# A change to a kernel

A Trainium2 kernel in Tile for eight cores. Each change is traced through the code before it is run; then its result is given, and at the end why.

## The inputs

From the reference program:

~~~python
D_MODEL = 1024
BATCH = 1
SEQ = 1024
DEPTH = 1
CHUNK = 64
D_MIX = D_MODEL
HEAD_DIM = 64
D_RWKV = D_MIX // 2
D_SB = D_MIX - D_RWKV
H_RWKV = D_RWKV // HEAD_DIM
H_SB = D_SB // HEAD_DIM
DECAY_LORA = 64
ICLR_LORA = 64
GATE_LORA = 128
VRES_LORA = 32
C_RWKV = 3 * D_RWKV + DECAY_LORA + ICLR_LORA + GATE_LORA
C_IN = C_RWKV + 3 * D_SB
SB_BLOCK = 128
N_EXPERTS = 32
TOP_K = 4
D_FF_EXPERT = D_MODEL
SWIGLU_ALPHA = 1.702
SWIGLU_LIMIT = 7.0
MOE_BLOCK = 128
NORM_EPS = 1e-6
GN_EPS = 1e-5 * HEAD_DIM
L2_EPS = 1e-12
kernel_name = 'hybrid_rwkv7_stickbreak_moe_adaln'
~~~

The reference program's inputs, by name, type and shape, before any split over the cores:

~~~text
x: bfloat16 [1, 1024, 1024]
c: bfloat16 [1, 1024]
norm1_g: bfloat16 [1, 1024]
norm2_g: bfloat16 [1, 1024]
ada_w: bfloat16 [1, 1024, 6144]
ada_b: bfloat16 [1, 6144]
w_in: bfloat16 [1, 1024, 3328]
shift_mu: bfloat16 [1, 1792]
decay_w0: bfloat16 [1, 512]
decay_up: bfloat16 [1, 64, 512]
iclr_a0: bfloat16 [1, 512]
iclr_up: bfloat16 [1, 64, 512]
gate_up: bfloat16 [1, 128, 512]
k_k: bfloat16 [1, 512]
k_a: bfloat16 [1, 512]
r_k: bfloat16 [1, 8, 64]
lnx_w: bfloat16 [1, 512]
lnx_b: bfloat16 [1, 512]
vres_down: bfloat16 [0, 512, 32]
vres_up: bfloat16 [0, 32, 512]
vres_b: bfloat16 [0, 512]
q_norm_g: bfloat16 [1, 64]
k_norm_g: bfloat16 [1, 64]
sb_out_g: bfloat16 [1, 512]
w_out: bfloat16 [1, 1024, 1024]
router_w: bfloat16 [1, 1024, 32]
router_b: bfloat16 [1, 32]
exp_w1: bfloat16 [1, 32, 1024, 2048]
exp_b1: bfloat16 [1, 32, 2048]
exp_w2: bfloat16 [1, 32, 1024, 1024]
exp_b2: bfloat16 [1, 32, 1024]
~~~

## The kernel

This version passes the check below. Parts that the changes do not touch are left out, as marked.

~~~python
import math
from contextlib import ExitStack
import concourse.bass as bass
import concourse.tile as tile
from concourse import mybir
BF = mybir.dt.bfloat16
F32 = mybir.dt.float32
F32R = mybir.dt.float32r
U32 = mybir.dt.uint32
I32 = mybir.dt.int32
ACT = mybir.ActivationFunctionType
ALU = mybir.AluOpType
AX = mybir.AxisListType
ALL8 = ("core_a", "core_b", "hbm")
GROUPS = [list(range(8))]
S_DEC = math.exp(-0.5)
CAP = 256
NB = CAP // 128
OVERFLOW = True
DBG = None
def input_shard_spec():
    return {
# ... lines 23 to 40 left out
def kernel(tc, ins, outs):
    nc = tc.nc
    pid = nc.partition_id()
    V, A, P, T, SY = nc.vector, nc.scalar, nc.gpsimd, nc.tensor, nc.sync
    es = ExitStack()
    def dbg(name, ap):
        if DBG is not None and name in DBG:
            SY.dma_start(DBG[name], ap)
    with es:
        pers = es.enter_context(tc.sbuf_pool(name="pers", bufs=1))
        dram = es.enter_context(tc.tile_pool(name="dram", bufs=1, space=bass.MemoryType.DRAM))
        def pt(shape, dt, name):
            return pers.tile(shape, dt, name=name)
        identf = pt([128, 128], F32, "identf")
        V.memset(identf[:], 0.0)
        P.affine_select(out=identf[:], in_=identf[:], compare_op=ALU.not_equal, fill=1.0, base=0,
                        pattern=[[-1, 128]], channel_multiplier=1)
        ident = pt([128, 128], BF, "ident")
# ... lines 59 to 76 left out
        P.affine_select(out=mask_ki[:, 0, :], in_=mask_ki[:, 0, :], compare_op=ALU.is_gt, fill=0.0, base=0,
                        pattern=[[1, 128]], channel_multiplier=-1)
        P.affine_select(out=mask_ki[:, 1, :], in_=mask_ki[:, 1, :], compare_op=ALU.is_ge, fill=0.0, base=0,
                        pattern=[[1, 128]], channel_multiplier=-1)
# ... lines 81 to 84 left out
        Hd = dram.tile([1024 + CAP, 1024], BF, name="Hd")
        part = [dram.tile([1024 + CAP, 512], BF, name=f"part{h}") for h in range(2)]
        modd = dram.tile([48, 128], F32, name="modd")
# ... lines 88 to 90 left out
        vr = pers.tile([33, 128], BF, name="vr")
# ... lines 92 to 94 left out
        SY.dma_start(vr[14:22, :], ins["norm1_g"][0, :].rearrange("(a b) -> a b", b=128))
        mu = ins["shift_mu"]
        A.dma_start(vr[22:23, 0:64], mu[0:1, bass.ds(pid * 64, 64)])
        A.dma_start(vr[23:24, 0:64], mu[0:1, bass.ds(pid * 64 + 512, 64)])
        for i, nm in enumerate(("decay_w0", "iclr_a0", "k_k", "k_a")):
            A.dma_start(vr[24 + i:25 + i, 0:64], ins[nm][0:1, :])
        A.dma_start(vr[28:29, 0:64], ins["r_k"][0, 0:1, :])
        A.dma_start(vr[29:30, 0:64], mu[0:1, bass.ds(pid * 64 + 1024, 64)])
        A.dma_start(vr[30:32, :], mu[0, 1536:1792].rearrange("(a b) -> a b", b=128))
        A.dma_start(vr[32:33, 0:64], ins["q_norm_g"][0:1, :])
        A.dma_start(vr[32:33, 64:128], ins["k_norm_g"][0:1, :])
        cols = pt([128, 33], F32, "cols")
        modall = pt([128, 8, 6], F32, "modall")
        modf = modall[:].rearrange("p a b -> p (a b)")
        zvb = zq.tile([128, 1025], F32, name="zvb")
        zc = zq.tile([128, 1025], F32, name="zc")
        zg = zq.tile([128, 1025], F32, name="zg")
        zr = zq.tile([128, 513], F32, name="zr")
        zk = zq.tile([128, 513], F32, name="zk")
        ze = zq.tile([128, 1024], F32, name="ze")
        bcol = pt([128, 5], F32, "bcol")
        with tc.sbuf_pool(name="pA", bufs=1) as pA, tc.psum_pool(name="psA", bufs=1) as psA:
            wada = pA.tile([128, 8, 768], BF, name="wada")
            for kt in range(0, 8, 4):
                SY.dma_start(wada[:, kt:kt + 4, :], ins["ada_w"][0, kt * 128:(kt + 4) * 128, :].rearrange("(t p) f -> p t f", p=128))
            w = pA.tile([128, 8, 640], BF, name="w")
            win = ins["w_in"][0].rearrange("(t p) c -> p t c", p=128)
            for off, dst in ((0, 0), (512, 64), (1024, 128), (2816, 192), (1792, 512), (2304, 576)):
                A.dma_start(w[:, :, dst:dst + 64], win[:, :, bass.ds(pid * 64 + off, 64)])
            A.dma_start(w[:, :, 256:512], win[:, :, 1536:1792])
            xr = ins["x"][0]
            xtok = pA.tile([128, 8, 1024], BF, name="xtok")
            for t in range(8):
                SY.dma_start(xtok[:, t, :], xr[t * 128:(t + 1) * 128, :])
            pv = psA.tile([128, 34], BF, name="pv", tag="m1")
            T.transpose(pv[:, 0:33], vr[:], ident[0:33, 0:33])
            V.tensor_copy(cols[:], pv[:, 0:33])
            V.tensor_copy(cols[64:128, 22:29], cols[0:64, 22:29])
            sc = pA.tile([128, 8], F32, name="sc")
            A.activation(sc[:], cols[:, 0:8], ACT.Sigmoid)
            V.tensor_tensor(sc[:], sc[:], cols[:, 0:8], op=ALU.mult)
            sc2 = pA.tile([128, 8, 2], BF, name="sc2")
            V.tensor_copy(sc2[:, :, 0], sc[:])
            V.tensor_tensor(sc2[:, :, 1], sc[:], sc2[:, :, 0], op=ALU.subtract)
            pm = psA.tile([128, 6, 2], F32, name="pm", tag="m1")
# ... lines 140 to 142 left out
            pms = pA.tile([128, 6, 2], F32, name="pms")
            V.tensor_copy(pms[:], pm[:])
            mine = pA.tile([128, 6], F32, name="mine")
            V.tensor_tensor(mine[:], pms[:, :, 0], pms[:, :, 1], op=ALU.add)
            V.tensor_tensor(mine[:], mine[:], cols[:, 8:14], op=ALU.add)
            with tc.collective(replica_groups=GROUPS, shared_outs=[modall[:]], sems=1) as cc:
                (recv,) = cc.sems
                n = cc.remote_dma_broadcast_einops(modall[:], mine[:], remote_sem=recv, repeat="R p f -> S p R f")
                cc.wait_inc(recv, n, acquire=[modall[:]])
            g1 = pA.tile([128, 8], F32, name="g1")
            V.tensor_scalar(g1[:], modf[:, 8:16], 1.0, None, op0=ALU.add)
            V.tensor_tensor(g1[:], g1[:], cols[:, 14:22], op=ALU.mult)
            sh2 = pA.tile([128, 8, 2], BF, name="sh2")
            V.tensor_copy(sh2[:, :, 0], modf[:, 0:8])
            V.tensor_tensor(sh2[:, :, 1], modf[:, 0:8], sh2[:, :, 0], op=ALU.subtract)
            ssq = pA.tile([128, 8], F32, name="ssq")
            junk = pA.tile([128, 1024], BF, name="junk")
            xT = pA.tile([128, 8, 1024], F32R, name="xT")
            for t in range(8):
                A.activation(junk[:], xtok[:, t, :], ACT.Square, accum_out=ssq[:, t:t + 1])
            for t in range(8):
                px = psA.tile([128, 8, 128], BF, name="px", tag="px", bufs=2)
# ... lines 165 to 170 left out
            rs = pA.tile([128, 8], F32, name="rs")
            A.activation(rs[:], ssq[:], ACT.Ln, bias=eps6[:], scale=1.0 / 1024)
            A.activation(rs[:], rs[:], ACT.Exp, scale=-0.5)
            rbc = pA.tile([128, 1024], F32, name="rbc")
            dg = pA.tile([128, 8, 128], F32R, name="dg")
            for t in range(8):
                P.tensor_scalar(dg[:, t, :], identf[:], rs[:, t:t + 1], None, op0=ALU.mult)
            for h in range(2):
                pr = psA.tile([128, 512], F32, name="pr", tag="m2")
                T.matmul(pr[:], onesr[:], dg[:, h * 4:(h + 1) * 4, :].rearrange("p a b -> p (a b)"), start=True, stop=True)
                A.copy(rbc[:, h * 512:(h + 1) * 512], pr[:])
            wr = pA.tile([128, 8, 640], F32R, name="wr")
# ... lines 183 to 187 left out
            pb = psA.tile([128, 5, 2], F32, name="pb", tag="m1")
            for ct in range(5):
                for kt in range(8):
                    T.matmul(pb[:, ct, :], w[:, kt, ct * 128:(ct + 1) * 128], sh2[:, kt, :], start=kt == 0, stop=kt == 7)
            pbs = pA.tile([128, 5, 2], F32, name="pbs")
            V.tensor_copy(pbs[:], pb[:])
            V.tensor_tensor(bcol[:], pbs[:, :, 0], pbs[:, :, 1], op=ALU.add)
            for ct in (2, 4, 0, 3, 1):
                pz = [psA.tile([128, 512], F32, name=f"pz{h}", tag="pz", bufs=4) for h in range(2)]
                for h in range(2):
                    for kt in range(8):
                        T.matmul(pz[h][:], wr[:, kt, ct * 128:(ct + 1) * 128], xT[:, kt, h * 512:(h + 1) * 512], start=kt == 0, stop=kt == 7)
# ... lines 200 to 214 left out
            pmt = psA.tile([48, 128], F32, name="pmt", tag="m2")
            T.transpose(pmt[:], modf, identf[:])
            mrow = pA.tile([48, 128], F32, name="mrow")
# ... lines 218 to 220 left out
        def load_w1(e, t):
            for kt in range(0, 8, 2):
                SY.dma_start(t[:, kt:kt + 2, :], ins["exp_w1"][0, e, kt * 128:(kt + 2) * 128, :].rearrange("(t p) f -> p t f", p=128))
        def load_w2(e, t):
            for kt in range(0, 8, 4):
                SY.dma_start(t[:, kt:kt + 4, :], ins["exp_w2"][0, e, kt * 128:(kt + 4) * 128, :].rearrange("(t p) f -> p t f", p=128))
        wR0 = es.enter_context(tc.sbuf_pool(name="wR0", bufs=1, side="right"))
        w1s, w2s = [None] * 3, [None] * 2
        w1s[0] = wR0.tile([128, 8, 2048], BF, name="w1a")
        wo = zp.tile([128, 8, 1024], BF, name="wo")
        SY.dma_start(wo[0:64, :, :], ins["w_out"][0, 0:512, :].rearrange("(r p) f -> p r f", p=64))
        SY.dma_start(wo[64:128, :, :], ins["w_out"][0, 512:1024, :].rearrange("(r p) f -> p r f", p=64))
        load_w1(0, w1s[0])
        zpad = zp.tile([128, 1024], BF, name="zpad")
        P.memset(zpad[:], 0.0)
        for h in range(2):
            P.dma_start(part[h][:].rearrange("(a p) f -> p a f", p=128), zpad[:, 0:512].rearrange("p (o f) -> p o f", o=1).to_broadcast([128, 8 + NB, 512]))
        P.dma_start(Hd[1024:1024 + CAP, :].rearrange("(a p) f -> p a f", p=128), zpad[:].rearrange("p (o f) -> p o f", o=1).to_broadcast([128, NB, 1024]))
        yT = zq.tile([128, 8, 128], BF, name="yT")
        yrecv = zp.tile([128, 8, 128], BF, name="yrecv")
        with ExitStack() as eb:
            pB = eb.enter_context(tc.sbuf_pool(name="pB", bufs=1))
            psB = eb.enter_context(tc.psum_pool(name="psB", bufs=1))
            class ps:
                @staticmethod
                def tile(shape, dt, name, tag="a", bufs=4):
                    t = psB.tile([128, 512 if dt == F32 else 1024], dt, name=name, tag=tag, bufs=bufs)
                    n = math.prod(shape[1:])
                    ap = t[0:shape[0], 0:n]
                    if len(shape) == 3:
                        ap = ap.rearrange("p (a b) -> p a b", b=shape[2])
                    elif len(shape) == 4:
                        ap = ap.rearrange("p (a b c) -> p a b c", b=shape[2], c=shape[3])
                    return ap
            lw = pB.tile([128, 64], F32, name="lw")
            lb = pB.tile([128, 64], F32, name="lb")
            og = pB.tile([128, 64], F32, name="og")
            rowb = pB.tile([128, 3, 64], BF, name="rowb")
# ... lines 259 to 263 left out
            lup = pB.tile([128, 64], BF, name="lup")
            A.dma_start(lup[0:64, :], ins["decay_up"][0])
            A.dma_start(lup[64:128, :], ins["iclr_up"][0])
            gup = pB.tile([128, 64], BF, name="gup")
            A.dma_start(gup[:], ins["gate_up"][0])
            omc = pB.tile([128, 5], F32, name="omc")
            muc = pB.tile([128, 5], F32, name="muc")
# ... lines 271 to 273 left out
            bs = pB.tile([128, 2], F32, name="bs")
# ... lines 275 to 278 left out
            def shift(out, z, n, i, bias):
                u = pB.tile([128, 1024], F32, name="u", tag="u", bufs=3)[:, 0:n]
                A.activation(u, z[:, 1:n + 1], ACT.Identity, bias=bias, scale=omc[:, i:i + 1])
                V.scalar_tensor_tensor(out, z[:, 0:n], muc[:, i:i + 1], u, op0=ALU.mult, op1=ALU.add)
# ... lines 283 to 286 left out
            R = zr[:, 0:512]
            shift(R, zr, 512, 0, bs[:, 0:1])
            K = zk[:, 0:512]
            shift(K, zk, 512, 1, bs[:, 1:2])
            VV = pB.tile([128, 1024], BF, name="VV")
            shift(VV[:], zvb, 1024, 2, bcol[:, 1:2])
            lo = pB.tile([128, 1024], BF, name="lo")
            A.activation(lo[0:64, :], cs[0:64], ACT.Tanh)
            V.tensor_copy(lo[64:128, :], cs[64:128])
            sg = pB.tile([128, 1024], BF, name="sg")
            A.activation(sg[:], gs, ACT.Sigmoid)
            sw = pB.tile([128, 512], F32, name="sw")
            aa = pB.tile([128, 512], F32, name="aa")
            gt = pB.tile([128, 8, 64], F32, name="gt")
            if True:
                pw = ps.tile([128, 512], F32, name="pw")
                pa = ps.tile([128, 512], F32, name="pa")
# ... lines 304 to 308 left out
                pg = ps.tile([128, 8, 64], F32, name="pg")
# ... lines 310 to 313 left out
            G = pB.tile([128, 512], F32, name="G")
            V.tensor_tensor_scan(G[:], sw[:], sw[:], 0.0, op0=ALU.add, op1=ALU.max)
            G3 = G[:].rearrange("p (c t) -> p c t", t=128)
            GC = pB.tile([128, 4, 128], F32, name="GC")
            V.tensor_tensor(GC[:], G3, G3[:, :, 63:64].to_broadcast([128, 4, 128]), op=ALU.subtract)
            GX = sw[:].rearrange("p (c t) -> p c t", t=128)
            V.tensor_tensor(GX, GC[:], GX, op=ALU.subtract)
            E1 = pB.tile([128, 4, 128], F32, name="E1")
# ... lines 322 to 326 left out
            gm = pB.tile([64, 10], F32, name="gm")
# ... lines 328 to 331 left out
            fd = pB.tile([64, 8], F32, name="fd")
            V.tensor_tensor(fd[:, 0:7], gm[:, 1:8], gm[:, 0:7], op=ALU.subtract)
            A.activation(fd[:, 0:7], fd[:, 0:7], ACT.Exp, scale=-S_DEC)
            q1 = pB.tile([128, 512], F32, name="q1")
            V.tensor_scalar(q1[:], K, cols[:, 26:27], None, op0=ALU.mult)
            sq = pB.tile([128, 1024], F32R, name="sq", tag="u", bufs=3)
            A.activation(sq[:, 0:512], q1[:], ACT.Square)
            rn = pB.tile([128, 1024], F32, name="rn", tag="u", bufs=3)
            KR = pB.tile([128, 4, 2, 128], BF, name="KR")
            kh = pB.tile([128, 512], BF, name="kh")
            nb = pB.tile([128, 512], BF, name="nb")
            rk = pB.tile([128, 512], BF, name="rk")
            kn = pB.tile([64, 1024], F32R, name="kn")
            qn = pB.tile([64, 1024], F32R, name="qn")
            zeb = ze
            if True:
                pn = ps.tile([128, 512], F32, name="pn")
# ... lines 349 to 352 left out
                kk = pB.tile([128, 512], F32, name="kk")
# ... lines 354 to 359 left out
                oka = pB.tile([128, 1], F32, name="oka")
# ... lines 361 to 366 left out
                sq2 = pB.tile([128, 1024], F32R, name="sq2", tag="u", bufs=3)
                rn = pB.tile([128, 1024], F32, name="rn2", tag="u", bufs=3)
                A.activation(sq2[:], zeb[:], ACT.Square)
                for h in range(2):
                    pq = ps.tile([128, 512], F32, name="pq")
# ... lines 372 to 376 left out
            vtok = pB.tile([128, 8, 128], BF, name="vtok")
            ktok = pB.tile([128, 8, 64], BF, name="ktok")
            btok = pB.tile([128, 8, 64], BF, name="btok")
            KW = pB.tile([128, 8, 2, 64], BF, name="KW")
            bon = pB.tile([128, 8], F32, name="bon")
            if True:
                p1 = ps.tile([128, 8, 128], BF, name="p1")
# ... lines 384 to 386 left out
                for src, dst in ((kh, ktok), (nb, btok), (None, None)):
                    p2 = ps.tile([128, 4, 2, 64], BF, name="p2")
# ... lines 389 to 393 left out
                pbo = ps.tile([128, 4, 2], F32, name="pbo")
# ... lines 395 to 397 left out
            XA = pB.tile([128, 8, 2, 128], BF, name="XA")
            XB = pB.tile([128, 8, 2, 128], BF, name="XB")
            if True:
                for c in range(8):
# ... lines 402 to 405 left out
                    for src, dst in ((kh, XA), (nb, XB)):
                        pm_ = ps.tile([128, 2, 128], F32, name="pm_")
                        T.matmul(pm_[:].rearrange("p a t -> p (a t)"), src[sl, js], rhs, start=True, stop=True)
                        V.tensor_tensor(dst[:, c, :, :], pm_[:], mask_ki[:], op=ALU.mult)
            lm = pB.tile([128, 7, 128], BF, name="lm")
            lmm = pB.tile([128, 2, 128], F32, name="lmm")
# ... lines 412 to 421 left out
            X = [pB.tile([128, 8, 128], BF, name=f"X{i}") for i in range(2)]
            Xt = [pB.tile([128, 8, 128], BF, name=f"Xt{i}") for i in range(2)]
            Pm = pB.tile([128, 8, 128], BF, name="Pm")
            At = pB.tile([128, 8, 128], BF, name="At")
# ... lines 426 to 428 left out
            if True:
                pX = ps.tile([128, 8, 128], BF, name="pX")
# ... lines 431 to 434 left out
                for l in range(1, 7):
                    V.tensor_tensor(At[:], XB[:, :, 0, :], lm[:, l, :].rearrange("p (o f) -> p o f", o=1).to_broadcast([128, 8, 128]), op=ALU.mult)
                    nx = 1 - cur
                    for g in range(2):
                        pp = ps.tile([128, 4, 128], F32, name="pp")
# ... lines 440 to 443 left out
                    for g in range(2):
                        gsl = slice(g * 4, g * 4 + 4)
                        pd = ps.tile([128, 4, 128], F32, name="pd")
# ... lines 447 to 450 left out
                        if l < 6:
                            pe = ps.tile([128, 4, 128], F32, name="pe")
# ... lines 453 to 457 left out
            TT = Xt[cur]
            M = pB.tile([128, 8, 2, 64], BF, name="M")
            PT = pB.tile([64, 8, 64], BF, name="PT")
            Rt = pB.tile([64, 8, 128], BF, name="Rt")
            S = pB.tile([64, 8, 64], BF, name="S")
            V.memset(S[:, 0, :], 0.0)
            yw = pB.tile([128, 8, 64], F32, name="yw")
            if True:
                pW = ps.tile([128, 8, 64], F32, name="pW")
# ... lines 467 to 469 left out
                for g in range(2):
                    pM = ps.tile([128, 4, 128], F32, name="pM")
# ... lines 472 to 475 left out
                pP = ps.tile([64, 8, 64], F32, name="pP")
# ... lines 477 to 480 left out
                for g in range(2):
                    pR = ps.tile([64, 4, 128], F32, name="pR")
# ... lines 483 to 487 left out
                pY = ps.tile([128, 8, 64], F32, name="pY")
                for c in range(8):
                    if c < 7:
                        pQ = ps.tile([64, 64], F32, name="pQ")
# ... lines 492 to 501 left out
            ycat = pB.tile([128, 8, 2, 64], BF, name="ycat")
            def bc(ap):
                return ap.rearrange("p (c o) -> p c o", o=1).to_broadcast([128, 8, 64])
            def rowbc(ap):
                return ap.rearrange("p (o f) -> p o f", o=1).to_broadcast([128, 8, 64])
            st = pB.tile([128, 8], F32, name="st")
# ... lines 508 to 510 left out
            ysq = pB.tile([128, 8, 64], F32, name="ysq")
# ... lines 512 to 521 left out
            negm = pB.tile([128, 128], BF, name="negm")
# ... lines 523 to 525 left out
            if True:
                po = ps.tile([128, 8, 64], F32, name="po", tag="po", bufs=1)
                for i in range(8):
                    n = (i + 1) * 128
                    cum = pB.tile([128, 1025], F32, name="cum", tag="cum", bufs=2)
                    P.memset(cum[:, n:n + 1], 1.0)
                    for s0 in range(0, n, 512):
                        e0 = min(n, s0 + 512)
                        pl = ps.tile([128, 512], F32, name="pl", tag="pl", bufs=2)[:, 0:e0 - s0]
# ... lines 535 to 541 left out
                    wgt = pB.tile([128, 1024], BF, name="wgt", tag="wgt", bufs=2)
                    V.tensor_tensor(wgt[:, 0:n], cum[:, 1:n + 1], cum[:, 0:n], op=ALU.subtract)
                    pwt = ps.tile([128, 8, 128], BF, name="pwt", tag="pwt", bufs=1)
                    for b in range(i + 1):
                        T.transpose(pwt[:, b, :], wgt[:, b * 128:(b + 1) * 128], ident[:])
                    wT = pB.tile([128, 8, 128], BF, name="wT", tag="wT", bufs=2)
# ... lines 548 to 550 left out
                ow = pB.tile([128, 8, 64], F32, name="ow")
# ... lines 552 to 554 left out
            so = pB.tile([128, 8], F32, name="so")
# ... lines 556 to 561 left out
            if True:
                py = ps.tile([128, 8, 128], BF, name="py")
# ... lines 564 to 572 left out
        w2s[0] = wR1.tile([128, 8, 1024], BF, name="w2a")
        w1s[1] = wR1.tile([128, 8, 2048], BF, name="w1b")
        w2s[1] = wR1.tile([128, 8, 1024], BF, name="w2b")
        x2 = zp.tile([128, 1024], F32, name="x2")
        g2b = zp.tile([128, 1024], F32, name="g2b")
        gates = zp.tile([128, 32], F32, name="gates")
        GR = zp.tile([128, 8, 4], F32, name="GR")
        b1 = zp.tile([128, 4, 16], F32, name="b1")
        b2 = zp.tile([128, 32], F32, name="b2")
        iotac = zp.tile([128, CAP], BF, name="iotac")
        dmy = zp.tile([128, NB], F32, name="dmy")
        info = zp.tile([128, 8, 4, 5], BF, name="info")
# ... lines 585 to 589 left out
        with tc.sbuf_pool(name="pC", bufs=1) as pC, tc.psum_pool(name="psO", bufs=1) as ps:
            mrows = pC.tile([128, 3, 1024], F32, name="mrows")
            md = modd[:].rearrange("a b -> (a b)")
            xm = pC.tile([128, 1024], BF, name="xm")
            A.dma_start(xm[:], ins["x"][0, bass.ds(pid * 128, 128), :])
            n2 = pC.tile([128, 1024], BF, name="n2")
            rw = pC.tile([128, 8, 32], BF, name="rw")
            rbb = pC.tile([128, 32], BF, name="rbb")
# ... lines 598 to 602 left out
            b1r = pC.tile([96, 128], BF, name="b1r")
# ... lines 604 to 606 left out
            load_w2(0, w2s[0])
            load_w1(1, w1s[1])
            rwf = pC.tile([128, 8, 32], F32, name="rwf")
            V.tensor_copy(rwf[:], rw[:])
            sq_ = pC.tile([128, 2], F32, name="sq_")
            for h in range(2):
                hs = slice(512 * h, 512 * h + 512)
                pmx = ps.tile([128, 512], F32, name="pmx", tag="pmx", bufs=2)
# ... lines 615 to 618 left out
                jk = pC.tile([128, 512], F32, name="jk", tag="jk")
                A.activation(jk[:], x2[:, hs], ACT.Square, accum_out=sq_[:, h:h + 1])
            dbg("x2", x2[:])
            rstd = pC.tile([128, 1], F32, name="rstd")
# ... lines 623 to 625 left out
            gg = pC.tile([128, 1024], F32, name="gg")
            V.scalar_tensor_tensor(gg[:], mrows[:, 2, :], 1.0, n2[:], op0=ALU.add, op1=ALU.mult)
            h2 = pC.tile([128, 1024], F32, name="h2")
            h2b = pC.tile([128, 1024], BF, name="h2b")
            h2T = pC.tile([128, 8, 128], F32, name="h2T")
# ... lines 631 to 640 left out
            for g in range(2):
                ph = ps.tile([128, 4, 128], F32, name="ph", tag="ph", bufs=2)
# ... lines 643 to 646 left out
            plg = ps.tile([128, 32], F32, name="plg")
            for kt in range(8):
                T.matmul(plg[:], h2T[:, kt, :], rwf[:, kt, :], start=kt == 0, stop=kt == 7)
            lg = pC.tile([128, 32], F32, name="lg")
            V.tensor_tensor(lg[:], plg[:], rbb[:], op=ALU.add)
            m8 = pC.tile([128, 8], F32, name="m8")
            V.max(m8[:], lg[:])
            mk = pC.tile([128, 32], F32, name="mk")
            V.tensor_scalar(mk[:], lg[:], m8[:, 3:4], None, op0=ALU.is_ge)
            nm = pC.tile([128, 1], F32, name="nm")
# ... lines 657 to 659 left out
            ssum = pC.tile([128, 1], F32, name="ssum")
# ... lines 661 to 664 left out
            with tc.collective(replica_groups=GROUPS, shared_outs=[GR[:]], sems=1) as cc:
                (recv,) = cc.sems
                n = cc.remote_dma_broadcast_einops(GR[:], gates[:].rearrange("p (s e) -> p s e", s=8), remote_sem=recv, rearrange="R p S f -> S p R f")
                cc.wait_inc(recv, n, acquire=[GR[:]])
            V.tensor_copy(w2s[1][:, 0, 0:1], GR[:, 0, 0:1])
            load_w2(1, w2s[1])
            pb1 = ps.tile([128, 96], BF, name="pb1")
# ... lines 672 to 675 left out
        with ExitStack() as ed:
            wR2 = es.enter_context(tc.sbuf_pool(name="wR2", bufs=1, side="right"))
            w1s[2] = wR2.tile([128, 8, 2048], BF, name="w1c")
            pD = ed.enter_context(tc.sbuf_pool(name="pD", bufs=1))
            ps = ed.enter_context(tc.psum_pool(name="psE", bufs=1))
            phs = [ps.tile([128, 2, CAP], F32, name=f"phs{i}") for i in range(3)]
            pos_ = [ps.tile([128, 2, CAP], F32, name=f"pos{i}") for i in range(2)]
            for t in phs + pos_:
                V.memset(t[:], 0.0)
            gsel = pD.tile([128, 8, 4], BF, name="gsel")
            V.tensor_scalar(gsel[:], GR[:], 0.0, None, op0=ALU.is_gt)
            pre = pD.tile([128, 9, 4], BF, name="pre")
# ... lines 688 to 692 left out
            posm = pD.tile([128, 32], F32, name="posm")
            sinfo = pD.tile([128, 4, NB, 5], F32, name="sinfo")
            idx = pD.tile([128, 4, NB], U32, name="idx")
            gate = pD.tile([128, 4, NB], F32, name="gate")
            t1 = pD.tile([128, 4, NB], F32, name="t1")
            t2 = pD.tile([128, 4, NB], F32, name="t2")
            cnt = pD.tile([128, 5], F32, name="cnt")
            cnti = pD.tile([1, 5], I32, name="cnti")
            xgs = [None] * 4
            pp_ = ps.tile([128, 512], F32, name="pp_", tag="ix", bufs=1)
# ... lines 703 to 710 left out
            def index(e):
                oh = pD.tile([128, 8, CAP], BF, name="oh", tag="yt", bufs=1)
                psi = ps.tile([128, 512], F32, name="psi", tag="ix", bufs=1)
                for r in range(8):
                    V.tensor_scalar(oh[:, r, :], iotac[:], posm[:, r * 4 + e:r * 4 + e + 1], None, op0=ALU.is_equal)
                for b in range(NB):
                    for r in range(8):
                        T.matmul(psi[:, b * 5:b * 5 + 5], oh[:, r, b * 128:(b + 1) * 128], info[:, r, e, :], start=r == 0, stop=r == 7)
                se = sinfo[:, e, :, :]
                V.tensor_copy(se, psi[:, 0:NB * 5].rearrange("p (b k) -> p b k", k=5))
                V.tensor_scalar(t2[:, e, :], se[:, :, 4], -1.0, 1.0, op0=ALU.mult, op1=ALU.add)
                V.tensor_tensor(t2[:, e, :], t2[:, e, :], dmy[:], op=ALU.mult)
                V.tensor_tensor(t1[:, e, :], se[:, :, 0], se[:, :, 1], op=ALU.add)
                V.tensor_tensor(idx[:, e, :], t1[:, e, :], t2[:, e, :], op=ALU.add)
                V.tensor_tensor(gate[:, e, :], se[:, :, 2], se[:, :, 3], op=ALU.add)
                xgs[e] = pD.tile([128, NB, 1024], BF, name="xg", tag="xg", bufs=3)
                for b in range(NB):
                    P.indirect_dma_start(out=xgs[e][:, b, :], out_offset=None, in_=Hd[:, :],
                                         in_offset=bass.IndirectOffsetOnAxis(ap=idx[:, e, b:b + 1], axis=0))
            def expert(e, w1, w2, sr):
                def dyn(ap):
                    return ap if sr is None else ap.shape_from_register(sr)
                XT = pD.tile([128, 8, CAP], BF, name="XT", tag="XT", bufs=2)
                for b in range(NB):
                    pxt = ps.tile([128, 8, 128], BF, name="pxt", tag="pxt", bufs=2)
                    for kt in range(8):
                        T.transpose(pxt[:, kt, :], xgs[e][:, b, kt * 128:(kt + 1) * 128], ident[:])
                    A.copy(XT[:, :, b * 128:(b + 1) * 128], pxt[:])
                act = pD.tile([128, 8, CAP], BF, name="act", tag="act", bufs=1)
                for f in range(8):
                    ph_ = phs[f % 3]
                    for gl in range(2):
                        for kt in range(8):
                            T.matmul(dyn(ph_[:, gl, :]), w1[:, kt, gl * 1024 + f * 128:gl * 1024 + (f + 1) * 128], dyn(XT[:, kt, :]), start=kt == 0, stop=kt == 7)
                    gl_ = pD.tile([128, CAP], F32, name="gl_", tag="gl_", bufs=2)
                    V.tensor_scalar(gl_[:], ph_[:, 0, :], b1[:, e, f:f + 1], 7.0, op0=ALU.add, op1=ALU.min)
                    sg_ = pD.tile([128, CAP], F32, name="sg_", tag="sg_", bufs=2)
                    A.activation(sg_[:], gl_[:], ACT.Sigmoid, scale=1.702)
                    ln_ = pD.tile([128, CAP], F32, name="ln_", tag="ln_", bufs=2)
                    V.tensor_scalar(ln_[:], ph_[:, 1, :], b1[:, e, 8 + f:9 + f], 8.0, op0=ALU.add, op1=ALU.min)
                    P.tensor_tensor(gl_[:], gl_[:], sg_[:], op=ALU.mult)
                    V.scalar_tensor_tensor(act[:, f, :], ln_[:], -6.0, gl_[:], op0=ALU.max, op1=ALU.mult)
                yt = pD.tile([128, 8, CAP], BF, name="yt", tag="yt", bufs=1)
                for h in range(2):
                    for d in range(4 * h, 4 * h + 4):
                        po = pos_[(d // 2) % 2][:, d % 2, :]
                        for kt in range(8):
                            T.matmul(dyn(po), w2[:, kt, d * 128:(d + 1) * 128], dyn(act[:, kt, :]), start=kt == 0, stop=kt == 7)
                        A.activation(yt[:, d, :], po, ACT.Identity, bias=b2[:, e * 8 + d:e * 8 + d + 1])
                    for b in range(NB):
                        pyt = ps.tile([128, 8, 128], BF, name="pyt", tag="pxt", bufs=2)
                        for d in range(4):
                            T.transpose(pyt[:, d, :], yt[:, 4 * h + d, b * 128:(b + 1) * 128], ident[:])
                        yg = pD.tile([128, 512], BF, name="yg", tag="yg", bufs=3)
                        V.tensor_scalar(yg[:].rearrange("p (a f) -> p a f", f=128), pyt[:, 0:4, :], gate[:, e, b:b + 1], None, op0=ALU.mult)
                        P.indirect_dma_start(out=part[h][:, :], out_offset=bass.IndirectOffsetOnAxis(ap=idx[:, e, b:b + 1], axis=0),
                                             in_=yg[:], in_offset=None, compute_op=ALU.add)
            if OVERFLOW:
                big = nc.values_load(cnti[0:1, 4:5], min_val=0, max_val=1024, skip_runtime_bounds_check_because="a count of tokens")
                with tc.If(big > CAP):
                    posr = pD.tile([128, 32], F32, name="posr")
                    V.tensor_copy(posr[:], posm[:])
                    with tc.For_i(0, 1024 // CAP - 1, 1):
                        V.tensor_scalar(posm[:], posm[:], -float(CAP), None, op0=ALU.add)
                        for e in range(4):
# ... lines 776 to 778 left out
                            expert(e, w1s[0], w2s[0], None)
                    V.tensor_copy(posm[:], posr[:])
                    load_w1(0, w1s[0])
                    load_w2(0, w2s[0])
            for e in range(4):
                index(e)
                if e == 0:
                    V.tensor_copy(w1s[2][:, 0, 0:1], xgs[0][:, 0, 0:1])
                    load_w1(2, w1s[2])
            for e in range(4):
# ... lines 789 to 791 left out
                expert(e, w1s[e % 3], w2s[e % 2], sr)
# ... lines 793 to 798 left out
            ov = outs[0][0].rearrange("(r p) f -> p r f", p=128)
            for h in range(2):
                hs = slice(512 * h, 512 * h + 512)
                red = pD.tile([128, 512], BF, name=f"red{h}")
                pv_ = part[h][0:1024, :]
                with tc.collective(replica_groups=GROUPS, shared_outs=[red[:]], shared_ins=[pv_], sems=1) as cc:
                    (recv,) = cc.sems
                    n = cc.remote_dma_broadcast_einops(red[:], pv_, remote_sem=recv, reduce="R (S p) f -> S p f", op=ALU.add)
                    cc.wait_inc(recv, n, acquire=[red[:]], acquire_for_writing=[pv_])
                fin = pD.tile([128, 512], F32, name=f"fin{h}")
                V.tensor_tensor(fin[:], red[:], g2b[:, hs], op=ALU.mult)
                finb = pD.tile([128, 512], BF, name=f"finb{h}")
                V.tensor_tensor(finb[:], fin[:], x2[:, hs], op=ALU.add)
                with tc.collective(replica_groups=GROUPS, shared_outs=[ev[:, h, :, :]], sems=1) as cc:
                    (recv,) = cc.sems
                    n = cc.remote_dma_broadcast_einops(ev[:, h, :, :], finb[:], remote_sem=recv, repeat="R p f -> S p R f")
                    cc.wait_inc(recv, n, acquire=[ev[:, h, :, :]])
                SY.dma_start(ov[:, :, hs], ev[:, h, :, :])
~~~

## The check

Each version is built for the chip and then run in the instruction-level simulator with its race detector on. The run must end, and the outputs must be finite and agree with the reference within bounds. A version can fail by a data race, a semaphore race, a deadlock, NaN or inf, wrong values, a read of memory that it has not written, or a refusal by the build. The simulator fills memory that was never written with NaN and refuses most reads of bytes that still belong to an earlier tile. Tile gives a tile its slot at its first write; tiles of one tag take their slots in the order in which the code first writes them, while other ready work may be reordered; a deadlock over slots is found when the kernel is built.

## Change 1, to the kernel above

~~~diff
--- before.py
+++ after.py
@@ -88,21 +88,21 @@
         zp = es.enter_context(tc.sbuf_pool(name="zp", bufs=1))
         ez = ExitStack()
         zq = ez.enter_context(tc.sbuf_pool(name="zq", bufs=1))
-        vr = pers.tile([33, 128], BF, name="vr")
+        vr = pers.tile([22, 128], BF, name="vr")
         V.memset(vr[:], 0.0)
         SY.dma_start(vr[0:8, :], ins["c"][0, :].rearrange("(a b) -> a b", b=128))
         SY.dma_start(vr[8:14, :], ins["ada_b"][0, :].rearrange("(a b) -> a b", b=128))
-        SY.dma_start(vr[14:22, :], ins["norm1_g"][0, :].rearrange("(a b) -> a b", b=128))
+        P.dma_start(vr[14:22, :], ins["norm1_g"][0, :].rearrange("(a b) -> a b", b=128))
         mu = ins["shift_mu"]
-        A.dma_start(vr[22:23, 0:64], mu[0:1, bass.ds(pid * 64, 64)])
-        A.dma_start(vr[23:24, 0:64], mu[0:1, bass.ds(pid * 64 + 512, 64)])
+        vs = pers.tile([12, 128], BF, name="vs")
+        V.memset(vs[:], 0.0)
+        P.dma_start(vs[0:3, 0:64], mu[0, 0:1536].rearrange("(a b) -> a b", b=512)[:, bass.ds(pid * 64, 64)])
+        P.dma_start(vs[3:5, :], mu[0, 1536:1792].rearrange("(a b) -> a b", b=128))
         for i, nm in enumerate(("decay_w0", "iclr_a0", "k_k", "k_a")):
-            A.dma_start(vr[24 + i:25 + i, 0:64], ins[nm][0:1, :])
-        A.dma_start(vr[28:29, 0:64], ins["r_k"][0, 0:1, :])
-        A.dma_start(vr[29:30, 0:64], mu[0:1, bass.ds(pid * 64 + 1024, 64)])
-        A.dma_start(vr[30:32, :], mu[0, 1536:1792].rearrange("(a b) -> a b", b=128))
-        A.dma_start(vr[32:33, 0:64], ins["q_norm_g"][0:1, :])
-        A.dma_start(vr[32:33, 64:128], ins["k_norm_g"][0:1, :])
+            P.dma_start(vs[5 + i:6 + i, 0:64], ins[nm][0:1, :])
+        P.dma_start(vs[9:10, 0:64], ins["r_k"][0, 0:1, :])
+        P.dma_start(vs[10:11, 0:64], ins["q_norm_g"][0:1, :])
+        P.dma_start(vs[10:11, 64:128], ins["k_norm_g"][0:1, :])
         cols = pt([128, 33], F32, "cols")
         modall = pt([128, 8, 6], F32, "modall")
         modf = modall[:].rearrange("p a b -> p (a b)")
@@ -119,17 +119,16 @@
                 SY.dma_start(wada[:, kt:kt + 4, :], ins["ada_w"][0, kt * 128:(kt + 4) * 128, :].rearrange("(t p) f -> p t f", p=128))
             w = pA.tile([128, 8, 640], BF, name="w")
             win = ins["w_in"][0].rearrange("(t p) c -> p t c", p=128)
-            for off, dst in ((0, 0), (512, 64), (1024, 128), (2816, 192), (1792, 512), (2304, 576)):
+            for off, dst in ((0, 0), (512, 64), (1024, 128), (2816, 192), (1792, 256), (2304, 320)):
                 A.dma_start(w[:, :, dst:dst + 64], win[:, :, bass.ds(pid * 64 + off, 64)])
-            A.dma_start(w[:, :, 256:512], win[:, :, 1536:1792])
+            A.dma_start(w[:, :, 384:640], win[:, :, 1536:1792])
             xr = ins["x"][0]
             xtok = pA.tile([128, 8, 1024], BF, name="xtok")
-            for t in range(8):
-                SY.dma_start(xtok[:, t, :], xr[t * 128:(t + 1) * 128, :])
+            for t in range(0, 8, 2):
+                SY.dma_start(xtok[:, t:t + 2, :], xr[t * 128:(t + 2) * 128, :].rearrange("(a p) f -> p a f", p=128))
             pv = psA.tile([128, 34], BF, name="pv", tag="m1")
-            T.transpose(pv[:, 0:33], vr[:], ident[0:33, 0:33])
-            V.tensor_copy(cols[:], pv[:, 0:33])
-            V.tensor_copy(cols[64:128, 22:29], cols[0:64, 22:29])
+            T.transpose(pv[:, 0:22], vr[:], ident[0:22, 0:22])
+            V.tensor_copy(cols[:, 0:22], pv[:, 0:22])
             sc = pA.tile([128, 8], F32, name="sc")
             A.activation(sc[:], cols[:, 0:8], ACT.Sigmoid)
             V.tensor_tensor(sc[:], sc[:], cols[:, 0:8], op=ALU.mult)
@@ -149,6 +148,11 @@
                 (recv,) = cc.sems
                 n = cc.remote_dma_broadcast_einops(modall[:], mine[:], remote_sem=recv, repeat="R p f -> S p R f")
                 cc.wait_inc(recv, n, acquire=[modall[:]])
+            pv2 = psA.tile([128, 34], BF, name="pv2", tag="m2")
+            T.transpose(pv2[:, 0:12], vs[:], ident[0:12, 0:12])
+            for d, o, k in ((22, 0, 2), (24, 5, 5), (29, 2, 3), (32, 10, 1)):
+                V.tensor_copy(cols[:, d:d + k], pv2[:, o:o + k])
+            V.tensor_copy(cols[64:128, 22:29], cols[0:64, 22:29])
             g1 = pA.tile([128, 8], F32, name="g1")
             V.tensor_scalar(g1[:], modf[:, 8:16], 1.0, None, op0=ALU.add)
             V.tensor_tensor(g1[:], g1[:], cols[:, 14:22], op=ALU.mult)
@@ -173,8 +177,8 @@
             A.activation(rs[:], rs[:], ACT.Exp, scale=-0.5)
             rbc = pA.tile([128, 1024], F32, name="rbc")
             dg = pA.tile([128, 8, 128], F32R, name="dg")
-            for t in range(8):
-                P.tensor_scalar(dg[:, t, :], identf[:], rs[:, t:t + 1], None, op0=ALU.mult)
+            V.tensor_tensor(dg[:], identf[:].rearrange("p (o f) -> p o f", o=1).to_broadcast([128, 8, 128]),
+                            rs[:].rearrange("p (t o) -> p t o", o=1).to_broadcast([128, 8, 128]), op=ALU.mult)
             for h in range(2):
                 pr = psA.tile([128, 512], F32, name="pr", tag="m2")
                 T.matmul(pr[:], onesr[:], dg[:, h * 4:(h + 1) * 4, :].rearrange("p a b -> p (a b)"), start=True, stop=True)
@@ -186,9 +190,12 @@
                 else:
                     A.activation(wr[:, kt, :], w[:, kt, :], ACT.Copy, scale=g1[:, kt:kt + 1])
             pb = psA.tile([128, 5, 2], F32, name="pb", tag="m1")
+            def wcol(t, kt, ct):
+                o = {0: 0, 1: 128, 2: 384, 3: 512, 4: 256}[ct]
+                return t[:, kt, o:o + 128]
             for ct in range(5):
                 for kt in range(8):
-                    T.matmul(pb[:, ct, :], w[:, kt, ct * 128:(ct + 1) * 128], sh2[:, kt, :], start=kt == 0, stop=kt == 7)
+                    T.matmul(pb[:, ct, :], wcol(w, kt, ct), sh2[:, kt, :], start=kt == 0, stop=kt == 7)
             pbs = pA.tile([128, 5, 2], F32, name="pbs")
             V.tensor_copy(pbs[:], pb[:])
             V.tensor_tensor(bcol[:], pbs[:, :, 0], pbs[:, :, 1], op=ALU.add)
@@ -196,7 +203,7 @@
                 pz = [psA.tile([128, 512], F32, name=f"pz{h}", tag="pz", bufs=4) for h in range(2)]
                 for h in range(2):
                     for kt in range(8):
-                        T.matmul(pz[h][:], wr[:, kt, ct * 128:(ct + 1) * 128], xT[:, kt, h * 512:(h + 1) * 512], start=kt == 0, stop=kt == 7)
+                        T.matmul(pz[h][:], wcol(wr, kt, ct), xT[:, kt, h * 512:(h + 1) * 512], start=kt == 0, stop=kt == 7)
                 for h in range(2):
                     rb = rbc[:, h * 512:(h + 1) * 512]
                     if ct == 0:
@@ -228,11 +235,14 @@
         w1s, w2s = [None] * 3, [None] * 2
         w1s[0] = wR0.tile([128, 8, 2048], BF, name="w1a")
         wo = zp.tile([128, 8, 1024], BF, name="wo")
+        V.tensor_copy(w1s[0][:, :, 0:1], zc[:, 8:16].rearrange("p (a o) -> p a o", o=1))
+        V.tensor_copy(wo[:, :, 0:1], zc[:, 8:16].rearrange("p (a o) -> p a o", o=1))
         SY.dma_start(wo[0:64, :, :], ins["w_out"][0, 0:512, :].rearrange("(r p) f -> p r f", p=64))
         SY.dma_start(wo[64:128, :, :], ins["w_out"][0, 512:1024, :].rearrange("(r p) f -> p r f", p=64))
         load_w1(0, w1s[0])
         zpad = zp.tile([128, 1024], BF, name="zpad")
         P.memset(zpad[:], 0.0)
+        V.tensor_scalar(zpad[:, 0:1], zc[:, 8:9], -3.0e38, None, op0=ALU.is_lt)
         for h in range(2):
             P.dma_start(part[h][:].rearrange("(a p) f -> p a f", p=128), zpad[:, 0:512].rearrange("p (o f) -> p o f", o=1).to_broadcast([128, 8 + NB, 512]))
         P.dma_start(Hd[1024:1024 + CAP, :].rearrange("(a p) f -> p a f", p=128), zpad[:].rearrange("p (o f) -> p o f", o=1).to_broadcast([128, NB, 1024]))
@@ -604,6 +614,8 @@
             A.dma_start(b1r[0:64, :], ins["exp_b1"][0].rearrange("e (c p) -> (e c) p", p=128))
             A.dma_start(b1r[64:96, :], ins["exp_b2"][0].rearrange("e (c p) -> (e c) p", p=128))
             SY.dma_start(g2b[:], md[5 * 1024:6 * 1024].partition_broadcast(128))
+            V.tensor_copy(w2s[0][:, :, 0:1], mrows[:, 1, 0:8].rearrange("p (a o) -> p a o", o=1))
+            V.tensor_copy(w1s[1][:, :, 0:1], mrows[:, 1, 0:8].rearrange("p (a o) -> p a o", o=1))
             load_w2(0, w2s[0])
             load_w1(1, w1s[1])
             rwf = pC.tile([128, 8, 32], F32, name="rwf")
@@ -666,7 +678,7 @@
                 (recv,) = cc.sems
                 n = cc.remote_dma_broadcast_einops(GR[:], gates[:].rearrange("p (s e) -> p s e", s=8), remote_sem=recv, rearrange="R p S f -> S p R f")
                 cc.wait_inc(recv, n, acquire=[GR[:]])
-            V.tensor_copy(w2s[1][:, 0, 0:1], GR[:, 0, 0:1])
+            V.tensor_copy(w2s[1][:, :, 0:1], GR[:, :, 0:1])
             load_w2(1, w2s[1])
             pb1 = ps.tile([128, 96], BF, name="pb1")
             T.transpose(pb1[:], b1r[:], ident[0:96, 0:96])
@@ -727,29 +739,38 @@
                 for b in range(NB):
                     P.indirect_dma_start(out=xgs[e][:, b, :], out_offset=None, in_=Hd[:, :],
                                          in_offset=bass.IndirectOffsetOnAxis(ap=idx[:, e, b:b + 1], axis=0))
-            def expert(e, w1, w2, sr):
-                def dyn(ap):
-                    return ap if sr is None else ap.shape_from_register(sr)
+            def xpose(e):
                 XT = pD.tile([128, 8, CAP], BF, name="XT", tag="XT", bufs=2)
                 for b in range(NB):
                     pxt = ps.tile([128, 8, 128], BF, name="pxt", tag="pxt", bufs=2)
                     for kt in range(8):
                         T.transpose(pxt[:, kt, :], xgs[e][:, b, kt * 128:(kt + 1) * 128], ident[:])
                     A.copy(XT[:, :, b * 128:(b + 1) * 128], pxt[:])
+                return XT
+            def stage1(e, w1, XT, dyn):
                 act = pD.tile([128, 8, CAP], BF, name="act", tag="act", bufs=1)
+                prev = None
+                def close(p):
+                    f, gl_, ln_ = p
+                    V.scalar_tensor_tensor(act[:, f, :], ln_[:], -6.0, gl_[:], op0=ALU.max, op1=ALU.mult)
                 for f in range(8):
                     ph_ = phs[f % 3]
                     for gl in range(2):
                         for kt in range(8):
                             T.matmul(dyn(ph_[:, gl, :]), w1[:, kt, gl * 1024 + f * 128:gl * 1024 + (f + 1) * 128], dyn(XT[:, kt, :]), start=kt == 0, stop=kt == 7)
-                    gl_ = pD.tile([128, CAP], F32, name="gl_", tag="gl_", bufs=2)
+                    gl_ = pD.tile([128, CAP], F32, name="gl_", tag="gl_", bufs=3)
                     V.tensor_scalar(gl_[:], ph_[:, 0, :], b1[:, e, f:f + 1], 7.0, op0=ALU.add, op1=ALU.min)
                     sg_ = pD.tile([128, CAP], F32, name="sg_", tag="sg_", bufs=2)
                     A.activation(sg_[:], gl_[:], ACT.Sigmoid, scale=1.702)
-                    ln_ = pD.tile([128, CAP], F32, name="ln_", tag="ln_", bufs=2)
+                    ln_ = pD.tile([128, CAP], F32, name="ln_", tag="ln_", bufs=3)
                     V.tensor_scalar(ln_[:], ph_[:, 1, :], b1[:, e, 8 + f:9 + f], 8.0, op0=ALU.add, op1=ALU.min)
                     P.tensor_tensor(gl_[:], gl_[:], sg_[:], op=ALU.mult)
-                    V.scalar_tensor_tensor(act[:, f, :], ln_[:], -6.0, gl_[:], op0=ALU.max, op1=ALU.mult)
+                    if prev is not None:
+                        close(prev)
+                    prev = (f, gl_, ln_)
+                close(prev)
+                return act
+            def stage2(e, w2, act, dyn):
                 yt = pD.tile([128, 8, CAP], BF, name="yt", tag="yt", bufs=1)
                 for h in range(2):
                     for d in range(4 * h, 4 * h + 4):
@@ -765,6 +786,7 @@
                         V.tensor_scalar(yg[:].rearrange("p (a f) -> p a f", f=128), pyt[:, 0:4, :], gate[:, e, b:b + 1], None, op0=ALU.mult)
                         P.indirect_dma_start(out=part[h][:, :], out_offset=bass.IndirectOffsetOnAxis(ap=idx[:, e, b:b + 1], axis=0),
                                              in_=yg[:], in_offset=None, compute_op=ALU.add)
+            index(0)
             if OVERFLOW:
                 big = nc.values_load(cnti[0:1, 4:5], min_val=0, max_val=1024, skip_runtime_bounds_check_because="a count of tokens")
                 with tc.If(big > CAP):
@@ -776,41 +798,56 @@
                             index(e)
                             load_w1(e, w1s[0])
                             load_w2(e, w2s[0])
-                            expert(e, w1s[0], w2s[0], None)
+                            stage2(e, w2s[0], stage1(e, w1s[0], xpose(e), lambda ap: ap), lambda ap: ap)
                     V.tensor_copy(posm[:], posr[:])
+                    index(0)
                     load_w1(0, w1s[0])
                     load_w2(0, w2s[0])
-            for e in range(4):
-                index(e)
-                if e == 0:
-                    V.tensor_copy(w1s[2][:, 0, 0:1], xgs[0][:, 0, 0:1])
-                    load_w1(2, w1s[2])
-            for e in range(4):
+            def mkdyn(e):
                 v = T.value_load(cnti[0:1, e:e + 1], min_val=1, max_val=CAP)
                 sr = T.shape_register(e)
                 T.move_shape([sr], [[(1, v)]])
-                expert(e, w1s[e % 3], w2s[e % 2], sr)
+                return lambda ap: ap.shape_from_register(sr)
+            XT = xpose(0)
+            V.tensor_copy(w1s[2][:, :, 0:1], XT[:, :, 0:1])
+            load_w1(2, w1s[2])
+            dyn = mkdyn(0)
+            for e in range(1, 4):
+                index(e)
+            for e in range(4):
+                act = stage1(e, w1s[e % 3], XT, dyn)
+                dyn0 = dyn
+                if e < 3:
+                    XT = xpose(e + 1)
+                    dyn = mkdyn(e + 1)
+                stage2(e, w2s[e % 2], act, dyn0)
                 if e == 0:
                     load_w2(2, w2s[0])
                     load_w1(3, w1s[0])
                 if e == 1:
                     load_w2(3, w2s[1])
             ev = wo[:].rearrange("p a b -> p (a b)").rearrange("p (h r f) -> p h r f", h=2, f=512)
+            ra = w1s[1][:].rearrange("p a b -> p (a b)")[:, 0:8192].rearrange("p (h r f) -> p h r f", h=2, f=512)
             ov = outs[0][0].rearrange("(r p) f -> p r f", p=128)
+            finb = [pD.tile([128, 512], BF, name=f"finb{h}") for h in range(2)]
+            fin = [pD.tile([128, 512], F32, name=f"fin{h}", tag="gl_", bufs=3) for h in range(2)]
+            pvs = [part[h][0:1024, :] for h in range(2)]
+            so = [ra[:, h, :, :] for h in range(2)]
+            with tc.collective(replica_groups=GROUPS, shared_outs=so, shared_ins=pvs, sems=2) as cc:
+                n = [cc.remote_dma_broadcast_einops(so[h], pvs[h], remote_sem=cc.sems[h], rearrange="R (S p) f -> S p R f") for h in range(2)]
+                for h in range(2):
+                    cc.wait_inc(cc.sems[h], n[h], acquire=[so[h]], acquire_for_writing=[pvs[h]])
             for h in range(2):
                 hs = slice(512 * h, 512 * h + 512)
-                red = pD.tile([128, 512], BF, name=f"red{h}")
-                pv_ = part[h][0:1024, :]
-                with tc.collective(replica_groups=GROUPS, shared_outs=[red[:]], shared_ins=[pv_], sems=1) as cc:
-                    (recv,) = cc.sems
-                    n = cc.remote_dma_broadcast_einops(red[:], pv_, remote_sem=recv, reduce="R (S p) f -> S p f", op=ALU.add)
-                    cc.wait_inc(recv, n, acquire=[red[:]], acquire_for_writing=[pv_])
-                fin = pD.tile([128, 512], F32, name=f"fin{h}")
-                V.tensor_tensor(fin[:], red[:], g2b[:, hs], op=ALU.mult)
-                finb = pD.tile([128, 512], BF, name=f"finb{h}")
-                V.tensor_tensor(finb[:], fin[:], x2[:, hs], op=ALU.add)
-                with tc.collective(replica_groups=GROUPS, shared_outs=[ev[:, h, :, :]], sems=1) as cc:
-                    (recv,) = cc.sems
-                    n = cc.remote_dma_broadcast_einops(ev[:, h, :, :], finb[:], remote_sem=recv, repeat="R p f -> S p R f")
-                    cc.wait_inc(recv, n, acquire=[ev[:, h, :, :]])
-                SY.dma_start(ov[:, :, hs], ev[:, h, :, :])
+                acc = phs[h][:].rearrange("p a b -> p (a b)")
+                for r in range(8):
+                    T.matmul(acc, ident[:], so[h][:, r, :], start=r == 0, stop=r == 7)
+                V.tensor_tensor(fin[h][:], acc, g2b[:, hs], op=ALU.mult)
+                V.tensor_tensor(finb[h][:], fin[h][:], x2[:, hs], op=ALU.add)
+            eo = [ev[:, h, :, :] for h in range(2)]
+            with tc.collective(replica_groups=GROUPS, shared_outs=eo, sems=2) as cc:
+                n = [cc.remote_dma_broadcast_einops(eo[h], finb[h][:], remote_sem=cc.sems[h], repeat="R p f -> S p R f") for h in range(2)]
+                for h in range(2):
+                    cc.wait_inc(cc.sems[h], n[h], acquire=[eo[h]])
+            for h in range(2):
+                SY.dma_start(ov[:, :, 512 * h:512 * h + 512], eo[h])
~~~

### Trace

1. Hunks in order.
 - `vr` shrinks to 22 rows. New `vs` [12,128] takes the other rows, on the Pool queue.
 - `w` column blocks move. `xtok` loads go in pairs. `pv` covers 22 columns.
 - `pv2` (tag m2) fills `cols[:, 22:33]` after the first collective.
 - `dg` becomes one Vector product. `wcol` maps ct to columns.
 - One-column seeds from `zc`, `mrows`, `GR` precede the loads of `w1s[0]`, `wo`, `w2s[0]`, `w1s[1]`, `w2s[1]`. `zpad[:, 0:1]` gains an `is_lt`.
 - `expert` splits into `xpose`, `stage1`, `stage2`; `gl_` and `ln_` go to bufs=3.
 - `index(0)` moves before the `If`, with a second `index(0)` at its end. The main loop is software-pipelined, and the `w1s[2]` seed reads `XT`.
 - The reduce collective becomes a gather into `ra` (on `w1s[1]`) plus identity matmuls into `phs[h]`. Both halves share one collective with two semaphores.

2. Do the columns still match? `vs` rows: 0-2 are mu at 0, 512, 1024; 3-4 are mu 1536:1792; 5-8 the four vectors; 9 `r_k`; 10 the norms; 11 zero. The copies (22,0,2), (24,5,5), (29,2,3), (32,10,1) give 22-23 mu0/512, 24-28 vectors and `r_k`, 29 mu1024, 30-31 mu1536, 32 norms. This is the old layout. Both memsets precede the row DMAs, so every transposed byte is written.

3. Is `pv2` safe in PSUM? Tags m1, m2, px×2, pz×4 make 8 banks, and m2 already exists. Its BF output has even count 12, unit step, so every pair fills an aligned word, which is the condition the Trainium skill's PSUM page gives. The order in m2 is pv2, then the two `pr`, then `pmt`, and Vector reads pv2 soon after it is written. No printed reader touches `cols[:, 22:33]` before those copies.

4. `w`: r 0, k 64, v 128, sb-v 192, 1792→256, 2304→320, 1536:1792→384:640. Formerly ct 2, 3 were at 256, 384 and ct 4 at 512; `wcol` gives 384, 512, 256. Both `w` and `wr` use it. Lines 183-187 are partly left out, but the printed branch scales whole rows `wr[:, kt, :]`. The pair load of `xtok` gives t=0: a=0,1, rows 0-255, which matches.

5. `dg[p,t,f] = identf[p,f]*rs[p,t]`: both inputs are SBUF, full 128 partitions starting at quadrant 0, F32, into F32R as before. It is legal on Vector and has the same values.

6. Seeds: `w1s[0][:, :, 0:1]` is [128,8,1] and so is `zc[:, 8:16]` rearranged. The loads then rewrite column 0 of all eight kt. `wo` is rewritten by its two 64-partition DMAs. `zpad[:, 0:1]` is 1 only if zc < -3e38, so 0 for finite data. The lines that write `zc` and `mrows` are left out. `w2s[1]` from `GR[:, :, 0:1]` reads after `cc.wait_inc(... acquire=[GR[:]])`.

7. `stage1`: trip f=0 writes gl_0, sg_0, ln_0; f=1 writes its own and closes 0; f=4 closes 3; f=7 closes 6, then the last `close(prev)` does 7. At most two gl_ and ln_ are live with three slots. `act[:, f, :]` gets all 8 rows. The `fin` tiles share tag gl_, so its slots grow to 2 KiB: 6 KiB against 2 before; ln_ adds 1 KiB; the separate fin (4 KiB) and red (2 KiB) go. Space falls by about 1 KiB.

8. Does `index` rebind what a later reader uses? `xgs[e] = pD.tile([128, NB, 1024], BF, name="xg", tag="xg", bufs=3)` makes a new tile at every traced call. Calls traced in order:
 - `index(0)` before the `If`: tile A, `xgs[0]=A`.
 - Inside the `For_i` body, traced once: tiles B, C, D, E for e=0..3, so `xgs[0]=B`.
 - Still inside the `If`, after `V.tensor_copy(posm[:], posr[:])`: `index(0)` makes tile F, `xgs[0]=F`.
 - After the `If`: `XT = xpose(0)` transposes `xgs[0][:, b, ...]`, which is F.
 Python runs the body of `with tc.If(big > CAP)` at trace time whatever `big` is, and `OVERFLOW = True`. So the name always ends at F.

9. Who writes F? Only the two `P.indirect_dma_start(out=xgs[e][:, b, :]...)` traced inside the `If`. If `big` is 256 or less at run time, they do not execute. A mean expert gets 1024·4/32 = 128 tokens, so 256 is twice the mean; the `If` is most likely not taken, though the printed lines do not fix the routing. A then holds the gathered rows of expert 0, and no instruction ever reads A.

10. Could F sit on A's bytes and be harmless? A has no reader, so it can be released after its gathers, and B to F then cycle through three slots. In rotating order A=0, B=1, C=2, D=0, E=1, F=2: F would be slot 2, whose bytes nothing in this pool wrote on the skipped path (B-E are also inside the `If`). They hold NaN fill or data of an earlier pool's tiles. If the allocator instead hands F slot 0, the bytes are A's, with the right values but belonging to an earlier tile, whose read the simulator may refuse. The printed lines do not show which slot is chosen.

11. Contrast with the other state redone in the `If`: `idx`, `gate`, `sinfo`, `posm` are single tiles written in place, so the skipped path keeps the values of the first `index(0)`. Only `xgs[0]` has been rebound. In the version before, `index(0)` was traced after the `If`, so its tile was written unconditionally.

12. Remaining pipeline. `index(1..3)` follow `xpose(0)`: four xg tiles on three slots, and the fourth waits for F's transposes, already earlier in code. oh and yt share one slot: oh of 1..3 come before yt of `stage2(0)`. XT has two slots: XT(e+1) is written while XT(e) is the other. pxt order is xpose(e+1) then pyt(e), consistent on the queue. No slot cycle appears. Shape registers are e=0..3, one each, and `dyn0` keeps the right one.

13. Weights: e=0 w1s[0],w2s[0]; e=1 w1s[1],w2s[1]; e=2 w1s[2],w2s[0] reloaded after e=0; e=3 w1s[0],w2s[1], both reloaded. `w1s[1]` is last read in `stage1(1)`, so `ra` may reuse its first 8192 elements; the peers' readiness rests on `shared_outs=so`.

14. Tail: `phs[h]` is 2·256 F32 = 2 KiB, one bank; eight matmuls with start at r=0 and stop at r=7 sum the eight partials in PSUM over all 512 columns. The two semaphores each get their own `wait_inc`, with `acquire` naming the half read next. `ev` on `wo` is used as before.

15. Weighing: steps 2-7 and 12-14 close. Step 8 stays open, since `xpose(0)` reads a tile whose only writers are in a conditional body that is probably skipped. It is met at the first expert's transposes. The expected form is a refused read of unwritten bytes or of another tile's bytes; NaN onward is the second form. Two escapes remain: F landing on A's slot with no objection, or inputs that overflow 256. The forecast is a failing read.

Verdict before the run: it reads memory that it has not written, or goes out of bounds (chance of passing: 27 in 100).

### Result

The version produced NaN or inf.

~~~text
concourse.bass_interp.WorkerFailure: Worker process crashed during simulation: 1 (exit code 1), 2 (exit code 1), 3 (exit code 1), 4 (exit code 1), 5 (exit code 1), 6 (exit code 1), 7 (exit code 1), 8 (exit code 1)
Worker 1 raised bass_rust.NonfiniteError: pxt_3205 has 4 nan elements, 0.0030517578125%
(The other workers' errors are in this exception's `raised`, and on stderr.)
~~~

## Trying a fix

Steps 8 to 10 found this: `pxt` is the tile `xpose` fills, and 4 of its 128·8·128 = 131072 elements are the printed 0.00305%. So few NaN suggests leftover bytes in F. The repair tried here is to leave `xgs[0]` on tile A, regathered in place inside the `If`.

~~~diff
--- before.py
+++ after.py
@@ -721,5 +721,5 @@
             V.tensor_scalar(cnt[:, 0:4], pp_[:, 32:36], 1.0, float(CAP), op0=ALU.max, op1=ALU.min)
             V.tensor_copy(cnti[:], cnt[0:1, :])
-            def index(e):
+            def index(e, xg=None):
                 oh = pD.tile([128, 8, CAP], BF, name="oh", tag="yt", bufs=1)
                 psi = ps.tile([128, 512], F32, name="psi", tag="ix", bufs=1)
@@ -736,5 +736,5 @@
                 V.tensor_tensor(idx[:, e, :], t1[:, e, :], t2[:, e, :], op=ALU.add)
                 V.tensor_tensor(gate[:, e, :], se[:, :, 2], se[:, :, 3], op=ALU.add)
-                xgs[e] = pD.tile([128, NB, 1024], BF, name="xg", tag="xg", bufs=3)
+                xgs[e] = pD.tile([128, NB, 1024], BF, name="xg", tag="xg", bufs=3) if xg is None else xg
                 for b in range(NB):
                     P.indirect_dma_start(out=xgs[e][:, b, :], out_offset=None, in_=Hd[:, :],
@@ -796,10 +796,10 @@
                         V.tensor_scalar(posm[:], posm[:], -float(CAP), None, op0=ALU.add)
                         for e in range(4):
-                            index(e)
+                            index(e, xgs[0])
                             load_w1(e, w1s[0])
                             load_w2(e, w2s[0])
                             stage2(e, w2s[0], stage1(e, w1s[0], xpose(e), lambda ap: ap), lambda ap: ap)
                     V.tensor_copy(posm[:], posr[:])
-                    index(0)
+                    index(0, xgs[0])
                     load_w1(0, w1s[0])
                     load_w2(0, w2s[0])
~~~

The first `index(0)` now always writes the tile that `xpose(0)` reads, and the overflow path regathers into it after the loop. No `xg` tile is allocated inside the `If`, so three slots still serve A and experts 1 to 3, with no added space. Inside the loop the shared tile only serialises gathers and transposes. The remaining risk is a fault hidden until now in the pipelined experts or in the paired tail collectives. Chance of passing: 76 in 100.

The patched version passed the check.

The run confirms that a tile written before the `If`, and written again in place inside it, removes the NaN; the patched version was not run on a chip. It does not show whose bytes F held. The patch cures the fault and keeps the early `index(0)` and the pipelined experts. The try says that the shared tile serialises gathers and transposes inside the loop, but they were in that order already. `oh` and `yt` share one slot, so the next `index` cannot fill `oh`, and so cannot gather, before the last reads of the previous expert's `yt`, which follow its transposes.

## Why change 1 failed

The rule, from the code: a name rebound in a conditional body keeps that binding afterwards, whether or not the body runs at run time. What is read through that name after the block must therefore be written on the skipped path too. Before the change `index(0)` stood after the `If`, so its tile was always filled.

A chip skipping the branch would feed expert 0 stale SBUF bytes and scatter-add the wrong results: harm by the code, not run.

The trace in hindsight. The forecast was right about the cause; step 8 decided it, with steps 9 and 11. One statement is false: step 15, "The expected form is a refused read of unwritten bytes or of another tile's bytes". The printed error is not such a refused read; the check on `pxt` raised NaN, which the trace had ranked second. The result settles step 9's doubt, since a taken branch would have filled the tile. Step 10's slot rotation was a guess, and its "NaN fill" alternative does not fit so few NaN elements. Steps 4 and 6 leaned on left-out lines. The recounts of steps 2, 3, 4, 7, 8 and 14 hold, and the patched version showed no second fault.

To carry over. When code inside a runtime conditional rebinds a Python name to another tile and the name is read after the block, check which tile the name holds there and whether the skipped path wrote it.
